# A change to a kernel

A Trainium2 kernel in raw Bass. Each change is traced through the code before it is run; then its result is given, and at the end why.

## The inputs

From the reference program:

~~~python
D_MODEL = 1024
BATCH = 1
SEQ = 256
DEPTH = 2
SSM_GROUPS = 32
SSM_GROUP_CH = 16
SSM_WIDTH = SSM_GROUPS * SSM_GROUP_CH
SSM_STATE = 64
DT_MIN = 0.001
DT_MAX = 0.1
N_HEADS = 8
HEAD_DIM = 64
ATTN_WIDTH = N_HEADS * HEAD_DIM
MOBA_BLOCK = 256
MOBA_TOPK = 3
Q_BLOCK = 128
ROPE_THETA = 10000.0
D_IN = SSM_WIDTH + 3 * ATTN_WIDTH + 2 * D_MODEL
N_GROUPS = 4
EXPERTS_PER_GROUP = 8
N_EXPERTS = N_GROUPS * EXPERTS_PER_GROUP
EXPERT_TOPK = 2
D_EXPERT = 512
EXPERT_ROWS = 256
NORM_EPS = 1e-6
kernel_name = "hybrid_s5_moba_hmoe_trunk"
~~~

The reference program's inputs, by name, type and shape:

~~~text
x: float32 [1, 256, 1024]
norm1_g: float32 [2, 1024]
w_in: float32 [2, 1024, 4096]
ssm_a_re: float32 [2, 32, 64]
ssm_a_im: float32 [2, 32, 64]
ssm_log_dt: float32 [2, 32]
ssm_b_re: float32 [2, 32, 64, 16]
ssm_b_im: float32 [2, 32, 64, 16]
ssm_c_re: float32 [2, 32, 16, 64]
ssm_c_im: float32 [2, 32, 16, 64]
ssm_d: float32 [2, 512]
w_glu: float32 [2, 512, 2048]
q_norm_g: float32 [2, 64]
k_norm_g: float32 [2, 64]
w_attn: float32 [2, 512, 1024]
w_out: float32 [2, 1024, 1024]
norm2_g: float32 [2, 1024]
router_w_group: float32 [2, 1024, 4]
router_b_group: float32 [2, 4]
router_w_expert: float32 [2, 1024, 32]
router_b_expert: float32 [2, 32]
w_gate_up: float32 [2, 32, 1024, 1024]
w_down: float32 [2, 32, 512, 1024]
~~~

## The kernel

This version passes the check below. Parts that the changes do not touch are left out, as marked.

~~~python
import math
from contextlib import ExitStack
import numpy as np
import concourse.bass as bass
from concourse import mybir
F32 = mybir.dt.float32
I32 = mybir.dt.int32
U32 = mybir.dt.uint32
ALU = mybir.AluOpType
ACT = mybir.ActivationFunctionType
AX = mybir.AxisListType
P = 128
DEPTH = 2
D = 1024
SEQ = 256
NT = SEQ // P
KC = D // P
HEADS, HD = 8, 64
GROUPS, GCH, NSTATE = 32, 16, 64
TILES = GROUPS * NSTATE // P
QUADS = TILES // 4
HALF = SEQ // 2
TW = HALF + 1
EXPERTS, EGROUPS, EPG = 32, 4, 8
FF = 512
SLOTS = 64
LANE = 32
TRIO = 3
UNITS = (EXPERTS + TRIO - 1) // TRIO
DUO = TRIO * (UNITS - 1)
UNIT_STEPS = 3 * UNITS
SLOT = 4096
RING = 9
OV_BLOCKS = 12
OV_PAIRS = OV_BLOCKS // 2
# ... lines 36 to 41 stand in the diff
ROUND15 = 1.5 * 2.0 ** 8
TWO_PI = 6.2831850
LOG2_E = 1.4426950408889634
LN2_HIGH = 0.693359375
LN2_LOW = 0.6931471805599453 - LN2_HIGH
GELU_C = 0.7978845608028654
GELU_CUBE = 0.044715
ATT_SCALE = HD ** -0.5
CONST = {}
_at = 0
for _name, _n in (("ident", P), ("ones", P), ("upto", P), ("causal", P), ("rope_a", NT * HD),
                  ("rope_b", NT * HD), ("slot", SLOTS), ("lane", P), ("expert", EXPERTS), ("egroup", EXPERTS),
                  ("step", TW), ("ov_limit", EXTRA), ("ov_block", OV_BLOCKS),
                  ("side", 2), ("gside", 2), ("odd_tile", 2), ("eps", 1), ("rank", EXPERTS), ("place", EXPERTS)):
    CONST[_name] = (_at, _at + _n)
    _at += _n
N_CONST = _at
VEC = {"norm1": (0, 8), "norm2": (8, 16), "skip": (16, 20), "a_re": (20, 36), "a_im": (36, 52)}
N_VEC = 52
def constants():
    c = np.zeros((P, N_CONST), np.float32)
    def put(name, value):
        a, b = CONST[name]
        c[:, a:b] = value
    row = np.arange(P)[:, None]
    col = np.arange(P)[None, :]
    put("ident", row == col)
    put("upto", row <= col)
    put("ones", 1.0)
    put("causal", np.where(col <= row, 0.0, -1e30))
    inv = (np.float32(10000.0) ** (-np.arange(0, HD, 2, dtype=np.float32) / np.float32(HD))).astype(np.float32)
    ang = np.arange(SEQ, dtype=np.float32)[:, None] * inv[None, :]
    cos, sin = np.cos(ang).astype(np.float32), np.sin(ang).astype(np.float32)
    a = np.concatenate([cos, cos], 1).reshape(NT, P, HD).transpose(1, 0, 2).reshape(P, -1)
    b = np.concatenate([-sin, sin], 1).reshape(NT, P, HD).transpose(1, 0, 2).reshape(P, -1)
    put("rope_a", a)
    put("rope_b", b)
    put("slot", 1 + np.arange(SLOTS))
    put("lane", 1 + np.arange(P) % LANE + LANE * (np.arange(P) < LANE))
    put("expert", np.arange(EXPERTS))
    put("egroup", 8 - EGROUPS + np.arange(EXPERTS) // EPG)
    put("step", np.arange(TW))
    put("ov_limit", SLOTS * np.arange(EXTRA))
    put("rank", TRIO - 1 - np.arange(EXPERTS) % TRIO)
    put("place", SLOT * (np.arange(EXPERTS) % TRIO))
    put("ov_block", np.arange(OV_BLOCKS) + 1)
    put("side", (row // NSTATE) == np.arange(2)[None, :])
    put("gside", (row // GCH) % 2 == np.arange(2)[None, :])
    put("odd_tile", (row // (2 * GCH)) % 2 == np.arange(2)[None, :])
    put("eps", EPS)
    return c
class Counted:
    def __init__(self, start, per):
        self.start, self.per, self.n = start, per, 0
    def add(self):
        self.n += 1
    def value(self):
        return self.start + self.n
    def next(self):
        self.add()
        return self.value()
    def close(self):
        assert self.n == self.per, (self.n, self.per)
def trunk(nc, x, norm1_g, w_in, ssm_a_re, ssm_a_im, ssm_log_dt, ssm_b_re, ssm_b_im, ssm_c_re, ssm_c_im,
          ssm_d, w_glu, q_norm_g, k_norm_g, w_attn, w_out, norm2_g, router_w_group, router_b_group,
          router_w_expert, router_b_expert, w_gate_up, w_down, consts, out):
    ctx = ExitStack()
    def sb(name, cols, dt=F32):
        return ctx.enter_context(nc.sbuf_tensor(name, [P, cols], dt))[:]
    per, ahead = {}, {}
    def signal(name, times=1, start=0):
        sem = ctx.enter_context(nc.semaphore(name))
        per[sem.name], ahead[sem.name] = times, start
        return sem
    def at(sem, rnd, k):
        return rnd * per[sem.name] + k + ahead[sem.name]
    def counted(sem, rnd):
        return Counted(at(sem, rnd, 0), per[sem.name])
    ps = ctx.enter_context(nc.psum_tensor("ps", [P, 8, 512], F32))[:]
    xs = sb("xs", NT * D).rearrange("p (t d) -> p t d", t=NT)
    hT_all = sb("hT", KC * SEQ)
    hT = hT_all.rearrange("p (k s) -> p k s", k=KC)
# ... lines 124 to 163 left out
    left = sb("left", EXPERTS)
    trio_tmp = sb("trio_tmp", NT * EXPERTS)
    trio_max = sb("trio_max", NT * UNITS)
    def const(name):
        a, b = CONST[name]
        return cst[:, a:b]
    def turned(name):
        a, b = VEC[name]
        return vec[:, a:b]
    pool_all = sb("pool_all", 11 * SLOT)
    def slot_cols(i):
        return pool_all[:, SLOT * i:SLOT * (i + 1)]
    def wide_slot(i):
        return slot_cols(i).rearrange("p (k n) -> p k n", n=D)
    def region(start):
        at_ = [start]
        def take(n):
            at_[0] += n
            return pool_all[:, at_[0] - n:at_[0]]
        return take
    a_ = region(4 * SLOT)
    turn_a = a_(2064).rearrange("p (h i t) -> p h i t", h=2, i=8)
    turn_b = a_(2064).rearrange("p (h i t) -> p h i t", h=2, i=8)
    b_tmp = a_(1024).rearrange("p (v i h) -> p v i h", v=4, i=TILES)
    b_exp = a_(1024).rearrange("p (r i g h) -> p r i g h", r=2, i=TILES, g=2)
    c_exp = a_(1024).rearrange("p (r q g s) -> p r q g s", r=2, q=QUADS, g=2)
    a_ = region(4 * SLOT)
    pre = a_(2048).rearrange("p (v i t) -> p v i t", v=4, i=4)
    post = a_(2048).rearrange("p (v i t) -> p v i t", v=4, i=4)
    wst = a_(1024).rearrange("p (v i t) -> p v i t", v=2, i=4)
    y1, y2, y3 = a_(128), a_(128), a_(128)
    qT = a_(1024).rearrange("p (c s) -> p c s", c=4)
    kT = a_(1024).rearrange("p (c s) -> p c s", c=4)
    probs = a_(1024)
    rope_tmp = a_(1024).rearrange("p (w n) -> p w n", w=2)
    rope_k_cols = a_(1024)
    vtok_cols = a_(1024)
    vtok = vtok_cols.rearrange("p (t n) -> p t n", t=NT)
    rms_inv = vtok_cols[:, 0:SEQ]
    exp_tmp = a_(128).rearrange("p (m n) -> p m n", m=4)
    one = a_(48).rearrange("p (m n) -> p m n", m=3)
    diag = a_(NT * P).rearrange("p (t s) -> p t s", t=NT)
    rope_tmp_k = rope_k_cols.rearrange("p (w n) -> p w n", w=2)
    squares = rope_k_cols.rearrange("p (t n) -> p t n", t=NT)
    a_ = region(7 * SLOT)
    uT = a_(1024).rearrange("p (q s) -> p q s", q=QUADS)
    att_gate = a_(2048).rearrange("p (u n) -> p u n", u=4)
    ssm_gate_ = a_(2048).rearrange("p (u n) -> p u n", u=4)
    mix_cols = a_(2048)
    glu_tmp = a_(1024).rearrange("p (u n) -> p u n", u=2)
    raw = mix_cols.rearrange("p (n c) -> p n c", n=4)
    mix = mix_cols.rearrange("p (t d) -> p t d", t=NT)
    junk = mix
    oT = hT[:, 0:4]
    a_ = region(9 * SLOT)
    b_lhs_cols = a_(2048)
    c_lhs_cols = a_(1536)
    cosT = a_(TILES * TW).rearrange("p (i t) -> p i t", i=TILES)
    sinT = a_(TILES * TW).rearrange("p (i t) -> p i t", i=TILES)
    edge = a_(32).rearrange("p (q r i) -> p q r i", q=QUADS, r=2)
    b_lhs = b_lhs_cols.rearrange("p (r o q s) -> p r o q s", r=2, o=2, q=QUADS)
    c_lhs = c_lhs_cols.rearrange("p (v q s) -> p v q s", v=3, q=QUADS)
    b_raw = b_lhs_cols[:, 0:512].rearrange("p (r i h) -> p r i h", r=2, i=TILES)
    c_raw = b_lhs_cols[:, 512:1024].rearrange("p (r q s) -> p r q s", r=2, q=QUADS)
    a_ = region(10 * SLOT + 3 * D)
    xT = xs.rearrange("p t (h c s) -> p t h c s", h=2, c=4)[:, :, 0]
    ybuf = xs.rearrange("p t (h n) -> p t h n", h=2)[:, :, 1]
    back = route_cols.rearrange("p (t s) -> p t s", t=NT)
    match = a_(256)
    pick = match
    backT = a_(256).rearrange("p (t s) -> p t s", t=NT)
    act_buf = rope_cols
    ffT = a_(512).rearrange("p (c s) -> p c s", c=4)
    x_rows = hT_all.rearrange("p (t k q) -> p t k q", t=NT, k=KC)
    x_cols = xs.rearrange("p t (q k) -> p t k q", k=KC)
    act_rows = ffT
    a_ = region(7 * SLOT)
    ov_sel = a_(OV_BLOCKS * NJ).rearrange("p (b j) -> p b j", b=OV_BLOCKS)
# ... lines 242 to 247 stand in the diff
    first_u = [signal(f"first_u{i}", 16) for i in range(2)]
    front_loads = [3, 3, 3, 2, 0, 0, 0, 0, 0, 1, 1]
    unit_loads = [UNITS // 2 + 3, UNITS + 2, UNITS + 1, UNITS, UNITS, UNITS - 1, UNITS - 1, UNITS - 1, UNITS - 2, UNITS // 2, 2]
    landed = [signal(f"landed{i}", 16 * (front_loads[i] + unit_loads[i])) for i in range(RING + 2)]
    tail_in = [signal(f"tail_in{n}", TRIO * 16) for n in range(7)]
    freed = signal("freed", 3)
    ov_landed = signal("ov_landed", 16 * 6 * OV_PAIRS)
    front_used = signal("front_used", FRONT_USES)
    unit_used = signal("unit_used", UNIT_STEPS, UNIT_STEPS)
    ov_used = signal("ov_used", 3 * OV_PAIRS, 1)
    stored = signal("stored", 64)
    act_order, std_ready, rstd_ready = signal("act_order"), signal("std_ready"), signal("rstd_ready", 2)
    x_turned, x_act, x_dve, router_ready = signal("x_turned", 4), signal("x_act", 3), signal("x_dve", 2), signal("router_ready")
    mid_std, mid_rstd = signal("mid_std", 2), signal("mid_rstd", 2)
    diag_ready, hT_mm, spread_mm, spread, hT_ready = signal("diag_ready", 2), signal("hT_mm", 4), signal("spread_mm"), signal("spread"), signal("hT_ready", 8)
    u_mm, uT_ready, k_mm = (signal(n) for n in ("u_mm", "uT_ready", "k_mm"))
    q_raw, k_raw, v_raw = (signal(n, 2) for n in ("q_raw", "k_raw", "v_raw"))
    rope_ready, qk_sq, qk_ss, qk_std = signal("rope_ready"), signal("qk_sq", 4), signal("qk_ss", 2), signal("qk_std", 2)
    qk_inv = signal("qk_inv", 2)
    q_roped, k_roped = signal("q_roped", 2), signal("k_roped", 2)
    qk_turned, qT_ready, kT_ready = signal("qk_turned", 2), signal("qT_ready", 2), signal("kT_ready", 2)
    scored, maxed, exped = signal("scored", 3), signal("maxed", 3), signal("exped", 16)
    p_turned, pT_ready, pv_done, o_ready = signal("p_turned", 3), signal("pT_ready", 6), signal("pv_done", 3), signal("o_ready", 3)
    normed = signal("normed", 6)
    bu_done, scanned, rotated, carried = signal("bu_done", 8), signal("scanned", 8), signal("rotated", 32), signal("carried", 4)
    saved, y_square = signal("saved", 4), signal("y_square", 16)
    y_done, y_ready, gelu_in, gelu_tanh, z_ready = (signal(n, 16 if n == "gelu_tanh" else 8) for n in ("y_done", "y_ready", "gelu_in", "gelu_tanh", "z_ready"))
    gate_mm, gate_out = signal("gate_mm", 6), signal("gate_out", 8)
    glu_mm, glu_tanh, glu_out = signal("glu_mm", 3), signal("glu_tanh", 4), signal("glu_out", 4)
    ya_mm, mixed = signal("ya_mm", 3), signal("mixed", 4)
    mixT_mm, mixT_act, mixT_dve = signal("mixT_mm", 4), signal("mixT_act", 2), signal("mixT_dve", 2)
    wo_done, x_mid, x_sum, x_new = signal("wo_done", 3), signal("x_mid", 4), signal("x_sum", 4), [signal(f"x_new{t}", 2) for t in range(NT)]
    vec_mm, vec_ready = signal("vec_mm"), signal("vec_ready")
    turn_ready, one_ready, turns_ready, tables_ready = signal("turn_ready"), signal("one_ready", 2), signal("turns_ready", 2), signal("tables_ready")
    sin_ready, half_ready = signal("sin_ready", 2), signal("half_ready", 2)
    f_ready, expanded = signal("f_ready"), signal("expanded", 4)
    bt_mm, ct_mm, b_ready, c_ready = signal("bt_mm"), signal("ct_mm"), signal("b_ready", 4), signal("c_ready", 3)
    logits_mm, group_max, group_exp, top_diff, top_exp = (signal(n, k) for n, k in (
        ("logits_mm", NT), ("group_max", 1), ("group_exp", 2), ("top_diff", 1), ("top_exp", 1)))
    assigned = signal("assigned", NT)
    pos_mm, routed, ov_listed = (signal(n) for n in ("pos_mm", "routed", "ov_listed"))
    spared = signal("spared", 2)
    x_rows_ready = signal("x_rows_ready", 2)
    dve_layer, dve_list = signal("dve_layer", 197), signal("dve_list", 25)
    settled = signal("settled")
    pool_layer = signal("pool_layer", 31)
    def pair_signals(prefix, pairs, gathers):
        s = {}
        s["match"] = signal(prefix + "match", gathers)
        for n in ("gathered", "xT"):
            s[n] = signal(prefix + n, 2 * gathers)
        for n in ("back", "tanh", "silu", "h", "ffT_mm", "backT_mm", "ffT", "backT", "y0_mm", "y0", "y1"):
            s[n] = signal(prefix + n, pairs)
        return s
    main, over = pair_signals("m_", UNITS, UNITS), pair_signals("ov_", OV_PAIRS, OV_PAIRS + 2)
    Y_BANK = (2, 2, 2, 2, 2, 2, 2, 7)
    GATE_BANK = (0, 1, 0, 1, 0, 3, 3, 3)
    GLU_BANK = (4, 6, 4, 6)
    WO_BANK = (4, 6)
    LOGIT_BANK = (4, 0)
    def wide(ap, axis, shape):
        return ap.unsqueeze(axis).to_broadcast([P] + list(shape))
    win_d = w_in.rearrange("l (k p) n -> l p k n", p=P)
    wattn_d = w_attn.rearrange("l (k p) n -> l p k n", p=P)
    wglu_d = w_glu.rearrange("l (k p) n -> l p k n", p=P)
    wout_d = w_out.rearrange("l (k p) n -> l p k n", p=P)
    wgu_d = w_gate_up.rearrange("l e (p k) n -> (l e) p k n", p=P)
    wdn_d = w_down.rearrange("l e (p k) n -> (l e) p k n", p=P)
    U0, V0, GS, GA = 0, D, 2 * D, 3 * D
    def flat(ap):
        return ap.rearrange("o p c n -> (o p) c n")
    def expert_part(index, i):
        if i >= 2 * TRIO:
            return flat(wdn_d[bass.ds(index, 1)])
        return flat(wgu_d[bass.ds(index, 1), :, 4 * (i // TRIO):4 * (i // TRIO) + 4, :])
# ... lines 323 to 330 stand in the diff
                sp.dma_start(wide_slot(i), flat(w[one_layer, :, k:k + 4, c:c + D])).then_inc(landed[i], 16)
            def load_glu(i, k):
                sp.dma_start(slot_cols(i).rearrange("p (k n) -> p k n", k=2),
                             flat(wglu_d[one_layer, :, k:k + 2, :])).then_inc(landed[i], 16)
            def load_layer(dst, src):
                sp.dma_start(dst, src).then_inc(layer_in, 16)
            def load_expert(i, index):
                sp.dma_start(wide_slot(i), expert_part(index, i)).then_inc(landed[i], 16)
            def load_setup(dst, src):
                sp.dma_start(dst, src).then_inc(setup_in, 16)
            if l:
                sp.wait_ge(unit_used, at(unit_used, l, -2))
            if l:
                load_rows(0, win_d, 0, U0)
                load_rows(1, win_d, 4, U0)
            else:
                for i in range(2):
                    sp.dma_start(wide_slot(i)[:, :, 0:512], flat(win_d[one_layer, :, 4 * i:4 * i + 4, 0:512])).then_inc(first_u[i], 16)
                sp.dma_start(cst[:, P:], consts[:, P:]).then_inc(const_in, 16)
                for i in range(2):
                    sp.dma_start(wide_slot(i)[:, :, 512:D], flat(win_d[one_layer, :, 4 * i:4 * i + 4, 512:D])).then_inc(landed[i], 16)
            for r, b in enumerate((ssm_b_re, ssm_b_im)):
                load_setup(b_raw[:, r], b[one_layer].rearrange("o (i g) s h -> (o g s) i h", g=2))
            for r, c in enumerate((ssm_c_re, ssm_c_im)):
                load_setup(c_raw[:, r], c[one_layer].rearrange("o (q g) h s -> (o g h) q s", q=QUADS))
            for w, g in enumerate((q_norm_g, k_norm_g)):
                load_setup(qk_gain[:, w], g[one_layer].to_broadcast([P, HD]))
            if l:
                sp.wait_ge(unit_used, at(unit_used, l, -1))
            load_rows(2, win_d, 0, V0)
            load_rows(3, win_d, 4, V0)
            load_layer(router_w[:, :, 0:4], router_w_group[one_layer].rearrange("o (k p) n -> (o p) k n", p=P))
            load_layer(router_w[:, :, 4:36], router_w_expert[one_layer].rearrange("o (k p) n -> (o p) k n", p=P))
            load_layer(router_b[:, 0:4], router_b_group[one_layer].to_broadcast([P, EGROUPS]))
            load_layer(router_b[:, 4:36], router_b_expert[one_layer].to_broadcast([P, EXPERTS]))
            sp.wait_ge(front_used, at(front_used, l, 1))
            load_rows(0, win_d, 0, GS)
            load_rows(1, win_d, 4, GS)
            sp.wait_ge(front_used, at(front_used, l, 2))
            load_rows(2, win_d, 0, GA)
            load_rows(3, win_d, 4, GA)
            sp.wait_ge(front_used, at(front_used, l, 3))
            load_glu(0, 0)
            load_glu(1, 2)
            sp.wait_ge(front_used, at(front_used, l, 4))
            sp.sem_inc(settled, 1)
            load_rows(2, wattn_d, 0, 0)
            load_expert(3, l * EXPERTS)
            sp.wait_ge(y_done, at(y_done, l, 8))
            load_rows(9, wout_d, 0, 0)
            load_rows(10, wout_d, 4, 0)
            sp.wait_ge(pv_done, at(pv_done, l, 3))
            sp.wait_ge(z_ready, at(z_ready, l, 8))
            sp.sem_inc(settled, 1)
            for i in range(4, 7):
                load_expert(i, l * EXPERTS + i % TRIO)
            sp.wait_ge(front_used, at(front_used, l, 5))
            sp.sem_inc(settled, 1)
            for i in range(2):
                load_expert(i, l * EXPERTS + i)
            sp.wait_ge(front_used, at(front_used, l, 6))
            sp.sem_inc(settled, 1)
            load_expert(2, l * EXPERTS + 2)
            sp.wait_ge(mixT_mm, at(mixT_mm, l, 4))
            sp.sem_inc(settled, 1)
            for i in range(7, 9):
                load_expert(i, l * EXPERTS + i % TRIO)
            sp.wait_ge(front_used, at(front_used, l, 7))
            sp.sem_inc(settled, 1)
            sp.dma_start(wide_slot(9), expert_part(l * EXPERTS + DUO, 0)).then_inc(landed[9], 16)
            sp.dma_start(wide_slot(10)[:, 0:3], expert_part(l * EXPERTS + DUO + 1, 0)[:, 0:3]).then_inc(landed[10], 16)
            def load_piece(i, index, a, b, sem):
                sp.dma_start(wide_slot(i)[:, a:b], expert_part(index, i)[:, a:b]).then_inc(sem, 16)
            duo, second = l * EXPERTS + DUO, l * EXPERTS + TRIO
            for n, (part, a, b) in enumerate(((0, 0, 1), (0, 1, 2), (0, 2, 4), (1, 0, 2), (1, 2, 4))):
                if n in (0, 1, 3):
                    sp.wait_ge(freed, at(freed, l, (1, 2, 0, 3)[n]))
                else:
# ... lines 409 to 441 left out
            sp.wait_ge(routed, at(routed, l, 1))
            sp.sem_inc(settled, 1)
            most = sp.value_load(ov_flag[0:1, 0:1], min_val=0, max_val=SEQ)
            with sp.If(most > 0):
                sp.wait_ge(ov_listed, at(ov_listed, l, 1))
                sp.wait_ge(over["match"], at(over["match"], l, 1))
                sp.sem_inc(settled, 1)
                sp.wait_ge(unit_used, at(unit_used, l, 3 * (UNITS - 1)))
                sp.sem_inc(settled, 1)
                with sp.Fori(0, OV_PAIRS) as i:
                    sp.wait_ge(ov_used, at(ov_used, l, i * 3))
                    for e in range(2):
                        expert = sp.value_load(ov_ids[0:1, bass.ds(i * 2 + e, 1)], min_val=0, max_val=EXPERTS - 1)
                        for part in range(3):
                            slot = TRIO * part + e
                            sp.dma_start(wide_slot(slot or 9), expert_part(l * EXPERTS + expert, slot)).then_inc(ov_landed, 16)
                sp.wait_ge(ov_used, at(ov_used, l, 3 * OV_PAIRS))
                sp.sem_inc(settled, 1)
            with sp.Else():
                sp.sem_inc(ov_landed, per[ov_landed.name])
            sp.nop()
            sp.wait_ge(unit_used, at(unit_used, l, 3 * (UNITS - 2) + 1))
            sp.sem_inc(settled, 1)
            for e in (1, 2):
                load_expert(e, last + e)
            for part in (1, 2):
                sp.wait_ge(unit_used, at(unit_used, l, 3 * (UNITS - 2) + part + 1))
                sp.sem_inc(settled, 1)
                for n, (a, b) in enumerate(((0, 2), (2, 3), (3, 4))):
                    if part == 2 and n == 2:
                        break
                    for e in range(TRIO):
                        load_piece(TRIO * part + e, last + e, a, b, tail_in[3 * part - 3 + n])
            for half in range(2):
                c = slice(512 * half, 512 * half + 512)
                for e in range(TRIO):
                    i = 2 * TRIO + e
                    sp.dma_start(wide_slot(i)[:, 3:4, c], expert_part(last + e, i)[:, 3:4, c]).then_inc(tail_in[5 + half], 16)
        for half in range(2):
            c = slice(512 * half, 512 * half + 512)
            for t in range(NT):
                sp.wait_ge(x_new[t], at(x_new[t], DEPTH - 1, half + 1))
            sp.dma_start(out.rearrange("o (t p) d -> p (o t) d", p=P)[:, :, c], xs[:, :, c]).then_inc(stored, 16)
        sp.wait_ge(stored, 16 * 2)
    @block.tensor
    def _(pe):
        def norm(n):
            for k in range(KC):
                if n and k % 4 == 0:
                    for t in range(NT):
                        pe.wait_ge(x_new[t], at(x_new[t], n - 1, k // 4 + 1))
                if n and k == 0:
                    pe.wait_ge(vec_ready, at(vec_ready, n, 1))
                for t in range(NT):
                    mm = pe.transpose(ps[:, k // 2, (k % 2) * SEQ + t * P:(k % 2) * SEQ + (t + 1) * P],
                                      xs[:, t, k * P:(k + 1) * P], const("ident"))
                if k % 2:
                    mm.then_inc(hT_mm, 1)
        def setup_vectors(n):
            pe.wait_ge(rows_in, at(rows_in, n, per[rows_in.name]))
            pe.sem_inc(settled, 1)
            pe.transpose(ps[:, 3 if n else 7, 0:N_VEC], rows[0:N_VEC, :],
                         const("ident")[0:N_VEC, 0:N_VEC]).then_inc(vec_mm, 1)
        def setup_inputs_matrix(l):
            pe.wait_ge(expanded, at(expanded, l, 4))
            pe.wait_ge(q_raw, at(q_raw, l, 2))
            pe.wait_ge(qk_sq, at(qk_sq, l, 2))
            for r in range(2):
                for q in range(QUADS):
                    mm = pe.transpose(ps[:, r, q * P:(q + 1) * P],
                                      b_exp[:, r, 4 * q:4 * q + 4].rearrange("p i g h -> p (i g h)"), const("ident"))
            mm.then_inc(bt_mm, 1)
        def setup_outputs_matrix(l):
            pe.wait_ge(k_raw, at(k_raw, l, 2))
            pe.wait_ge(qk_sq, at(qk_sq, l, 4))
            for r in range(2):
                for q in range(QUADS):
                    mm = pe.transpose(ps[:, 2 + r, q * P:(q + 1) * P],
                                      c_exp[:, r, q].rearrange("p g s -> p (g s)"), const("ident"))
# ... lines 521 to 526 stand in the diff
        for l in range(DEPTH):
            def weights(i, turn):
                pe.wait_ge(landed[i], at(landed[i], l, 16 * (turn + 1)))
            def project_u():
                for k in range(KC):
                    pe.wait_ge(hT_ready, at(hT_ready, l, k + 1))
                    if k % 4 == 0 and l:
                        weights(k // 4, 0)
                    elif k % 4 == 0:
                        pe.wait_ge(first_u[k // 4], 16)
                    for c in range(4):
                        mm = pe.matmul(ps[:, 4 + c // 2, (c % 2) * SEQ:(c % 2 + 1) * SEQ],
                                       wide_slot(k // 4)[:, k % 4, c * P:(c + 1) * P], hT[:, k],
                                       start=(k == 0 and c % 2 == 0), stop=(k == KC - 1), skip_group_check=True)
                mm.then_inc(u_mm, 1)
            def spread_rms():
                pe.wait_ge(diag_ready, at(diag_ready, l, 2))
                for t in range(NT):
                    mm = pe.matmul(ps[:, 6, t * P:(t + 1) * P], const("ones"), diag[:, t], start=True, stop=True)
                mm.then_inc(spread_mm, 1)
            def project_qk(which):
                if which == "q":
                    pe.wait_ge(hT_ready, at(hT_ready, l, KC))
                bank, slot, col = {"q": (0, 0, 512), "k": (2, 2, 0)}[which]
                for k in range(KC):
                    if k % 4 == 0:
                        weights(slot + k // 4, 0)
                    for t in range(NT):
                        mm = pe.matmul(ps[:, bank + t], hT[:, k, t * P:(t + 1) * P],
                                       wide_slot(slot + k // 4)[:, k % 4, col:col + 512], start=(k == 0), stop=(k == KC - 1))
                mm.then_inc(k_mm if which == "k" else front_used, 1)
            def project_v(t):
                if t == 0:
                    pe.wait_ge(uT_ready, at(uT_ready, l, 1))
                    pe.wait_ge(vec_ready, at(vec_ready, l, 1))
                for k in range(KC):
                    mm = pe.matmul(ps[:, 6 + t], hT[:, k, t * P:(t + 1) * P], wide_slot(2 + k // 4)[:, k % 4, 512:D],
                                   start=(k == 0), stop=(k == KC - 1))
                if t == NT - 1:
                    mm.then_inc(front_used, 1)
            def scan_input(k):
                half, q = divmod(k, 4)
                if k == 0:
                    pe.wait_ge(uT_ready, at(uT_ready, l, 1))
                if k == 0:
                    pe.wait_ge(b_ready, at(b_ready, l, 4))
                if k == 1:
                    pe.wait_ge(v_raw, at(v_raw, l, 2))
                if k >= 2:
                    pe.wait_ge(scanned, at(scanned, l, k - 1))
                for part in range(2):
                    for j in (0, 2, 1, 3):
                        r = slice(64 * (j // 2), 64 * (j // 2) + 64)
                        mm = pe.matmul(ps[:, 4 + 2 * (k % 2) + j // 2, (2 * part + j % 2) * P:(2 * part + j % 2 + 1) * P],
                                       b_lhs[r, part, j % 2, q], uT[r, q, half * HALF:(half + 1) * HALF],
                                       start=True, stop=True)
                mm.then_inc(bu_done, 1)
            def scan_output(k):
                q = k % 4
                if k == 0:
                    pe.wait_ge(c_ready, at(c_ready, l, 3))
                if 1 <= k < 7:
                    pe.wait_ge(y_ready, at(y_ready, l, k))
                pe.wait_ge(rotated, at(rotated, l, 4 * (k + 1)))
                for v in range(4):
                    for j in range(4):
                        mm = pe.matmul(ps[32 * j:32 * j + 32, Y_BANK[k], 0:P],
                                       c_lhs[:, (0, 1, 2, 2)[v], q, 32 * j:32 * j + 32], post[:, v, j],
                                       start=(v == 0), stop=(v == 3), skip_group_check=True)
                mm.then_inc(y_done, 1)
            def turn_heads(w):
                if w == 0:
                    pe.wait_ge(q_roped, at(q_roped, l, 2))
                    pe.wait_ge(gate_out, at(gate_out, l, 5))
                else:
                    pe.wait_ge(k_roped, at(k_roped, l, 2))
                    pe.wait_ge(qT_ready, at(qT_ready, l, 2))
                for t in range(NT):
                    for c in range(4):
# ... lines 606 to 721 left out
            def turn_x(t, half):
                pe.wait_ge(x_mid, at(x_mid, l, 2 * t + half + 1))
                for c in range(4 * half, 4 * half + 4):
                    bank = 1 if t and c >= 6 else 2 * t + half
                    mm = pe.transpose(ps[:, bank, (c % 4) * P:(c % 4 + 1) * P], xs[:, t, c * P:(c + 1) * P], const("ident"))
# ... lines 727 to 746 left out
            def keep_x(t):
                for half in range(2):
                    pe.matmul(ps[:, 4 + 2 * t + half], const("ident"), xs[:, t, 512 * half:512 * half + 512],
# ... lines 750 to 971 left out
    def _(act):
# ... lines 973 to 982 left out
        def norm_squares(n):
            for t in range(NT):
                act.activation(junk[:, t], xs[:, t], ACT.Square, accum_out=ssq[:, t:t + 1]).then_inc(act_order, 1)
# ... lines 986 to 1001 left out
        act.wait_ge(x_in, 32)
        norm_squares(0)
        for l in range(DEPTH):
# ... lines 1005 to 1114 left out
            def x_square(t, half):
                c = slice(512 * half, 512 * half + 512)
                act.activation(rope_cols, xs[:, t, c], ACT.Square, accum_out=mid_ss[:, t, half:half + 1]).then_inc(act_order, 1)
# ... lines 1118 to 1170 left out
            for half in range(2):
                act.wait_ge(x_sum, at(x_sum, l, 2 * half + 1))
                act.copy(xs[:, 0, 512 * half:512 * half + 512], ps[:, 4 + half]).then_inc(x_new[0], 1)
# ... lines 1174 to 1178 left out
    def _(ve):
# ... lines 1180 to 1222 left out
            ve.tensor_scalar(p, r, 1.0 / math.factorial(7), None, ALU.mult).then_inc(dve_layer, 1)
            ve.wait_ge(dve_layer, S.next())
            for m in range(6, 0, -1):
                ve.scalar_tensor_tensor(p, p, 1.0 / math.factorial(m), r, ALU.add, ALU.mult).then_inc(dve_layer, 1)
                ve.wait_ge(dve_layer, S.next())
            return ve.scalar_tensor_tensor(out, p, 1.0, power, ALU.add, ALU.mult)
        def take_vectors(n):
            ve.wait_ge(vec_mm, at(vec_mm, n, 1))
            ve.tensor_copy(vec, ps[:, 3 if n else 7, 0:N_VEC]).then_inc(vec_ready, 1)
            ve.wait_ge(vec_ready, at(vec_ready, n, 1))
        def setup_first(n, S):
            ve.wait_ge(dt_in, at(dt_in, n, 16))
            exp(S, log_dt, log_dt, GROUPS).then_inc(dve_layer, 1)
            ve.wait_ge(dve_layer, S.next())
            a_re, a_im = turned("a_re"), turned("a_im")
            steps = log_dt.rearrange("p (i g) -> p i g", g=2)
            for g in range(2):
                ve.tensor_copy(dt_[64 * g:64 * g + 64], steps[64 * g:64 * g + 64, :, g]).then_inc(dve_layer, 1)
                ve.wait_ge(dve_layer, S.next())
            ve.tensor_tensor(sc0, a_re, dt_, ALU.mult).then_inc(dve_layer, 1)
            ve.wait_ge(dve_layer, S.next())
            ve.tensor_tensor(theta, a_im, dt_, ALU.mult).then_inc(dve_layer, 1)
            ve.wait_ge(dve_layer, S.next())
            ve.tensor_scalar(turns_lo, theta, float(1.0 / (2.0 * np.pi)), None, ALU.mult).then_inc(dve_layer, 1)
            ve.wait_ge(dve_layer, S.next())
            ve.tensor_scalar(sc1, turns_lo, ROUND, ROUND, ALU.add, ALU.subtract).then_inc(dve_layer, 1)
            ve.wait_ge(dve_layer, S.next())
            ve.tensor_tensor(turns_lo, turns_lo, sc1, ALU.subtract).then_inc(dve_layer, 1)
            ve.wait_ge(dve_layer, S.next())
            ve.tensor_scalar(turns_hi, turns_lo, ROUND15, ROUND15, ALU.add, ALU.subtract).then_inc(dve_layer, 1)
            ve.wait_ge(dve_layer, S.next())
            ve.tensor_tensor(turns_lo, turns_lo, turns_hi, ALU.subtract).then_inc(dve_layer, 1)
            ve.wait_ge(dve_layer, S.next())
            ve.tensor_tensor(one[:, 0], turns_hi, turns_lo, ALU.add).then_inc(turn_ready, 1)
            ve.tensor_tensor(den, a_re, a_re, ALU.mult).then_inc(dve_layer, 1)
            ve.wait_ge(dve_layer, S.next())
            ve.tensor_tensor(sc1, a_im, a_im, ALU.mult).then_inc(dve_layer, 1)
            ve.wait_ge(dve_layer, S.next())
            ve.tensor_tensor(den, den, sc1, ALU.add).then_inc(dve_layer, 1)
            ve.wait_ge(dve_layer, S.next())
            ve.reciprocal(den, den).then_inc(dve_layer, 1)
            ve.wait_ge(dve_layer, S.next())
            exp(S, decay, sc0, TILES).then_inc(dve_layer, 1)
            ve.wait_ge(dve_layer, S.next())
            ve.wait_ge(one_ready, at(one_ready, n, 2))
            ve.tensor_tensor(one[:, 2], one[:, 2], one[:, 2], ALU.mult).then_inc(dve_layer, 1)
            ve.wait_ge(dve_layer, S.next())
            ve.tensor_scalar(one[:, 2], one[:, 2], -2.0, 1.0, ALU.mult, ALU.add).then_inc(dve_layer, 1)
            ve.wait_ge(dve_layer, S.next())
            ve.tensor_tensor(a_bar_re, decay, one[:, 2], ALU.mult).then_inc(dve_layer, 1)
            ve.wait_ge(dve_layer, S.next())
            ve.tensor_tensor(a_bar_im, decay, one[:, 1], ALU.mult).then_inc(dve_layer, 1)
            ve.wait_ge(dve_layer, S.next())
            ve.tensor_scalar(sc0, a_bar_re, 1.0, None, ALU.subtract).then_inc(dve_layer, 1)
            ve.wait_ge(dve_layer, S.next())
            ve.tensor_tensor(f_re, sc0, a_re, ALU.mult).then_inc(dve_layer, 1)
            ve.wait_ge(dve_layer, S.next())
            ve.tensor_tensor(sc1, a_bar_im, a_im, ALU.mult).then_inc(dve_layer, 1)
            ve.wait_ge(dve_layer, S.next())
            ve.tensor_tensor(f_re, f_re, sc1, ALU.add).then_inc(dve_layer, 1)
            ve.wait_ge(dve_layer, S.next())
            ve.tensor_tensor(f_re, f_re, den, ALU.mult).then_inc(dve_layer, 1)
            ve.wait_ge(dve_layer, S.next())
            ve.tensor_tensor(f_im, a_bar_im, a_re, ALU.mult).then_inc(dve_layer, 1)
            ve.wait_ge(dve_layer, S.next())
            ve.tensor_tensor(sc1, sc0, a_im, ALU.mult).then_inc(dve_layer, 1)
            ve.wait_ge(dve_layer, S.next())
            ve.tensor_tensor(f_im, f_im, sc1, ALU.subtract).then_inc(dve_layer, 1)
            ve.wait_ge(dve_layer, S.next())
            ve.tensor_tensor(f_im, f_im, den, ALU.mult).then_inc(f_ready, 1)
        def setup_second(n, S):
            for h in range(2):
                ve.wait_ge(half_ready, at(half_ready, n, h + 1))
                b = turn_b[:, h]
                ins = ve.tensor_scalar(cosT[:, 8 * h:8 * h + 8], b, -2.0, 1.0, ALU.mult, ALU.add)
                if h == 0:
                    ins.then_inc(dve_layer, 1)
                    ve.wait_ge(dve_layer, S.next())
                else:
                    ins.then_inc(tables_ready, 1)
                    ve.wait_ge(sin_ready, at(sin_ready, n, 2))
# ... lines 1304 to 1309 stand in the diff
            L = counted(dve_layer, l)
            for ap, value in ((glog[:, :, 0:8 - EGROUPS], -BIG), (ov_slot, -1.0), (ov_weight, 0.0), (chosen[:, TRIO * (UNITS - 1):], 1.0)):
                ve.memset(ap, value).then_inc(dve_layer, 1)
                ve.wait_ge(dve_layer, L.next())
            setup_first(l, L)
            ve.wait_ge(spread_mm, at(spread_mm, l, 1))
            ve.tensor_copy(rms_inv, ps[:, 6, 0:SEQ]).then_inc(spread, 1)
            ve.wait_ge(spread, at(spread, l, 1))
            ve.wait_ge(u_mm, at(u_mm, l, 1))
            ve.tensor_tensor(uT, ps[:, 4:6].rearrange("p b (q s) -> p (b q) s", q=2), wide(rms_inv, 1, [QUADS, SEQ]),
                             ALU.mult).then_inc(uT_ready, 1)
            angles(L, 0)
            angles(L, 1)
            setup_second(l, L)
            def head_rms(w):
                ve.wait_ge(qk_sq, at(qk_sq, l, 2 * w + 2))
                ve.tensor_reduce(head_ss[:, 2 * w:2 * w + 2], squares.rearrange("p t (h d) -> p t h d", h=HEADS), AX.X,
                                 ALU.add).then_inc(qk_ss, 1)
                ve.wait_ge(qk_std, at(qk_std, l, w + 1))
                ve.reciprocal(head_ss[:, 2 * w:2 * w + 2], head_rs[:, 2 * w:2 * w + 2]).then_inc(qk_inv, 1)
            head_rms(0)
            head_rms(1)
            def scan(k):
                half, q = divmod(k, 4)
                tiles = slice(4 * q, 4 * q + 4)
                b = 4 + 2 * (k % 2)
                ve.wait_ge(bu_done, at(bu_done, l, k + 1))
                cs, sn = (x[:, tiles, 0:HALF].rearrange("p (b j) t -> p b j t", b=2) for x in (cosT, sinT))
                re, im = (ps[:, b:b + 2, r * SEQ:(r + 1) * SEQ].rearrange("p b (j t) -> p b j t", j=2) for r in range(2))
                out4 = [pre[:, v].rearrange("p (b j) t -> p b j t", b=2) for v in range(4)]
                if k > 0:
                    ve.wait_ge(scanned, at(scanned, l, k))
                for o, x, table in ((0, re, cs), (1, im, sn), (2, im, cs), (3, re, sn)):
                    ve.tensor_tensor(out4[o], x, table, ALU.mult).then_inc(dve_layer, 1)
                    L.add()
                ve.wait_ge(dve_layer, L.value() - 2)
                ve.tensor_tensor(pre[:, 0], pre[:, 0], pre[:, 1], ALU.add).then_inc(dve_layer, 1)
                ve.wait_ge(dve_layer, L.next() - 1)
                ve.tensor_tensor(pre[:, 2], pre[:, 2], pre[:, 3], ALU.subtract).then_inc(dve_layer, 1)
                ve.wait_ge(dve_layer, L.next())
                if k > 0:
                    ve.wait_ge(rotated, at(rotated, l, 4 * k))
                if 0 < k <= 4:
                    ve.wait_ge(saved, at(saved, l, k))
                if half:
                    ve.wait_ge(carried, at(carried, l, q + 1))
                for j in range(4):
                    for r in range(2):
                        first = 0.0 if half == 0 else carry[:, r, 4 * q + j:4 * q + j + 1]
                        ins = ve.tensor_tensor_scan(wst[:, r, j], decay[:, 4 * q + j:4 * q + j + 1].to_broadcast([P, HALF]),
                                                    pre[:, 2 * r, j], first, ALU.mult, ALU.add)
                ins.then_inc(scanned, 1)
            def skip(k):
                half, q = divmod(k, 4)
                ve.wait_ge(y_done, at(y_done, l, k + 1))
                if k > 0:
                    ve.wait_ge(z_ready, at(z_ready, l, k))
                ve.scalar_tensor_tensor(y1, uT[:, q, half * HALF:(half + 1) * HALF], turned("skip")[:, q:q + 1],
                                        ps[:, Y_BANK[k], 0:P], ALU.mult, ALU.add).then_inc(y_ready, 1)
            def softmax_in(b):
                ve.wait_ge(scored, at(scored, l, b + 1))
                if b > 0:
                    ve.wait_ge(pv_done, at(pv_done, l, b))
                bank = (0, 2, 0)[b]
                flat_ps = ps[:, bank:bank + 2].rearrange("p b n -> p (b n)")
                if b == 0:
                    v, w = (z.rearrange("p (s k) -> p s k", s=8) for z in (probs, flat_ps))
                    ve.tensor_tensor(v, w, wide(const("causal"), 1, [8, P]), ALU.add).then_inc(dve_layer, 1)
                    ve.wait_ge(dve_layer, L.next())
                    ve.tensor_reduce(row_max, v, AX.X, ALU.max).then_inc(dve_layer, 1)
                    ve.wait_ge(dve_layer, L.next())
                    n = 8
                else:
                    v, w = (z.rearrange("p (s c k) -> p s c k", s=4, c=2) for z in (probs, flat_ps))
                    ve.tensor_copy(v[:, :, 0], w[:, :, 0]).then_inc(dve_layer, 1)
                    ve.wait_ge(dve_layer, L.next())
                    ve.tensor_tensor(v[:, :, 1], w[:, :, 1], wide(const("causal"), 1, [4, P]), ALU.add).then_inc(dve_layer, 1)
                    ve.wait_ge(dve_layer, L.next())
                    ve.tensor_reduce(row_max[:, 0:4], probs.rearrange("p (s k) -> p s k", s=4), AX.X, ALU.max).then_inc(dve_layer, 1)
# ... lines 1389 to 1445 left out
            def residual(t, half):
# ... lines 1447 to 1451 left out
                ve.scalar_tensor_tensor(xs[:, t, c], ps[:, WO_BANK[t] + half], 0.5, xs[:, t, c], ALU.mult, ALU.add).then_inc(x_mid, 1)
# ... lines 1453 to 1634 left out
            for _ in range(4):
# ... lines 1636 to 1729 left out
            for half in range(2):
                ve.wait_ge(x_sum, at(x_sum, l, 2 * half + 2))
                ve.tensor_copy(xs[:, 1, 512 * half:512 * half + 512], ps[:, 6 + half]).then_inc(x_new[1], 1)
# ... lines 1733 to 1737 left out
    def _(pool):
# ... lines 1739 to 1854 left out
~~~

## The check

Each version is built for the chip and then run in the instruction-level simulator with its race detector on. The run must end, and the outputs must be finite and agree with the reference within bounds. A version can fail by a data race, a semaphore race, a deadlock, NaN or inf, wrong values, a read of memory that it has not written, or a refusal by the build. The simulator fills memory that was never written with NaN and refuses most reads of bytes that still belong to an earlier tile.

## Change 1, to the kernel above

~~~diff
--- before.py
+++ after.py
@@ -36,6 +36,7 @@
 EXTRA = SEQ // SLOTS
 NJ = EXTRA * EXPERTS
 FRONT_USES = 7
+WARM = 5
 EPS = 1e-6
 BIG = 3.0e38
 ROUND = 1.5 * 2.0 ** 23
@@ -242,6 +243,7 @@
     ov_tmp = a_(OV_BLOCKS * NJ).rearrange("p (b j) -> p b j", b=OV_BLOCKS)
     ov_on, ov_cum, ov_v = a_(NJ), a_(NJ), a_(NJ)
     ov_at = a_(OV_BLOCKS)
+    zeroed = signal("zeroed")
     const_in, x_in = signal("const_in", 16), signal("x_in", 32)
     layer_in = signal("layer_in", 5 * 16)
     rows_in, setup_in, dt_in = signal("rows_in", 5 * 16), signal("setup_in", 6 * 16), signal("dt_in", 16)
@@ -323,8 +325,8 @@
     block = ctx.enter_context(nc.Block())
     @block.sync
     def _(sp):
+        sp.dma_start(xs, x.rearrange("o (t p) d -> p (o t) d", p=P)).then_inc(x_in, 16)
         sp.dma_start(const("ident"), consts[:, 0:P]).then_inc(x_in, 16)
-        sp.dma_start(xs, x.rearrange("o (t p) d -> p (o t) d", p=P)).then_inc(x_in, 16)
         for l in range(DEPTH):
             one_layer = bass.ds(l, 1)
             def load_rows(i, w, k, c):
@@ -521,6 +523,9 @@
             mm.then_inc(ct_mm, 1)
         pe.sem_inc(unit_used, ahead[unit_used.name])
         pe.sem_inc(ov_used, ahead[ov_used.name])
+        pe.wait_ge(zeroed, 1)
+        for _ in range(WARM):
+            pe.matmul(ps[:, 6], hT_all[:, 0:P], hT_all[:, P:P + 512], start=True, stop=True)
         pe.wait_ge(x_in, 32)
         norm(0)
         setup_vectors(0)
@@ -1304,6 +1309,7 @@
                     ve.wait_ge(tables_ready, at(tables_ready, n, 1))
         take_vectors(0)
         norm_turned(0, turned("norm1"))
+        ve.memset(hT_all[:, 0:P + 512], 0.0).then_inc(zeroed, 1)
         ve.wait_ge(const_in, 16)
         norm_scale(0)
         for l in range(DEPTH):
~~~

### Trace

1. The hunks in order.
 - Hunk 1: new constant `WARM = 5`.
 - Hunk 2: new semaphore `zeroed`, from `signal("zeroed")`, so per = 1 and ahead = 0.
 - Hunk 3: on the sync queue the `xs` load now precedes the `ident` load; both increment `x_in`.
 - Hunk 4: on the tensor queue, before `pe.wait_ge(x_in, 32)` and `norm(0)`, a wait `zeroed >= 1`, then five matmuls into `ps[:, 6]` reading `hT_all[:, 0:128]` and `hT_all[:, 128:640]`.
 - Hunk 5: on the vector queue, after `take_vectors(0)` and `norm_turned(0, turned("norm1"))`, a memset of `hT_all[:, 0:640]` that increments `zeroed`.

2. Do `WARM` and the new name collide or run short? `WARM` is read only by `for _ in range(WARM)`. `zeroed` takes one more semaphore. The printed signal list is long and an exact total is not formed here; growth is one.

3. Can the DMA swap let a reader start early? The two loads each add 16, and the printed readers, tensor and scalar, wait `x_in >= 32`. That value needs both loads complete, in whichever order they land. The Trainium skill's page "DMA: Bandwidth & Descriptors" says the full count is what proves landing, and 32 is the full count of both. The swap closes on `pe.wait_ge(x_in, 32)` and `act.wait_ge(x_in, 32)`.

4. Are the new operands legal? `hT_all` has KC * SEQ = 8 * 256 = 2048 fp32 columns, so 0:640 is inside. The stationary operand is [128, 128], the moving one [128, 512], and the output is [128, 512] fp32, which is 2 KiB, one bank. `start=True, stop=True` on each of the five makes each its own group, all from the same engine. The memset is fp32 in SBUF on the vector engine. All legal.

5. Who meets `zeroed >= 1`? The only increment in the diff, for a name that did not exist before, is the memset's `.then_inc(zeroed, 1)`. Its count starts at 0. So the tensor queue stands at `pe.wait_ge(zeroed, 1)` until the vector queue reaches the memset. Is everything ahead of the memset on the vector queue free of the tensor engine?

6. The vector queue before the memset first runs `take_vectors(0)`. With n = 0 its first line is `ve.wait_ge(vec_mm, at(vec_mm, n, 1))`. `signal("vec_mm")` has per 1 and ahead 0, so the value is 0 * 1 + 1 + 0 = 1. The wait is for `vec_mm >= 1`.

7. Who raises `vec_mm` to 1? The transpose in `setup_vectors(n)`: `pe.transpose(ps[:, 3 if n else 7, 0:N_VEC], ...).then_inc(vec_mm, 1)`. Its first call is `setup_vectors(0)`, two statements after `pe.wait_ge(x_in, 32)`, and so after `pe.wait_ge(zeroed, 1)`. The only tensor instructions ahead of the new wait in that place are `pe.sem_inc(unit_used, ...)` and `pe.sem_inc(ov_used, ...)`, which touch neither semaphore.

8. Is there any schedule that escapes? Tensor: `wait zeroed >= 1` (0), then five matmuls, `norm(0)`, `setup_vectors(0)` giving `vec_mm` = 1. Vector: `wait vec_mm >= 1` (0), then the copy, `norm_turned`, the memset giving `zeroed` = 1. Each side's increment sits behind its own wait in a single in-order instruction stream. This is raw code with explicit streams, so nothing moves the memset earlier. The cycle holds at the first trip, with both counts at 0, before any layer of the loop runs. No timing of DMAs changes it.

9. Does `norm_turned` matter too? Its body is left out. Its place before the memset also puts the memset after work that by its name belongs to the normalisation, and `project_u` later reads `hT[:, k]`, whose columns 0:640 the memset covers. If `norm_turned` writes `hT`, zeros would replace k = 0, 1 and half of k = 2. That cannot be settled from the printed lines, and it would be met only past the wait of step 6.

10. Would bank 6 be a problem? `spread_rms` writes `ps[:, 6, ...]` and the vector engine reads it after `spread_mm`; the warm matmuls precede these on the tensor queue, and matmuls complete in program order according to the Trainium skill's page "TensorE: Matmul & The Clock Gate". This closes, though it is never reached.

11. Weighing: the swap, shapes and bank are harmless; the possible overwrite of `hT` is later and uncertain. The circular wait between `zeroed` and `vec_mm` is certain on every schedule and comes first. The forecast is that the tensor and vector engines block at their first waits, the others then starve, and the run does not end.

Verdict before the run: it deadlocks (chance of passing: 2 in 100).

### Result

The version deadlocked.

~~~text
DeadlockException: Deadlock detected!
simulate(): machine quiescent with 49 timeline(s) still parked — deadlock:
  core 0 I-5393: parked on SemWait { wait: SyncWait { sync_type: semaphore, id: 199, ant_name: Some("turn_ready"), wait_mode: sem_ge_imm, wait_value: Some(1), wait_reg: None }, receive_overhead_ns: 8 }
  core 0 I-5979: parked on SemWait { wait: SyncWait { sync_type: semaphore, id: 197, ant_name: Some("vec_mm"), wait_mode: sem_ge_imm, wait_value: Some(1), wait_reg: None }, receive_overhead_ns: 7 }
  core 0 I-72: parked on SemWait { wait: SyncWait { sync_type: semaphore, id: 129, ant_name: Some("front_used"), wait_mode: sem_ge_imm, wait_value: Some(1), wait_reg: None }, receive_overhead_ns: 0 }
[cut]
~~~

## Trying a fix

Steps 7 and 8 found this fault: I-5979, parked on `vec_mm` >= 1, is the vector side of their cycle. The memset has to raise `zeroed` before `take_vectors(0)`; there it also precedes the `hT` writes feared in step 9.

~~~diff
--- before.py
+++ after.py
@@ -1308,7 +1308,7 @@
                     ve.wait_ge(sin_ready, at(sin_ready, n, 2))
                     ve.wait_ge(tables_ready, at(tables_ready, n, 1))
+        ve.memset(hT_all[:, 0:P + 512], 0.0).then_inc(zeroed, 1)
         take_vectors(0)
         norm_turned(0, turned("norm1"))
-        ve.memset(hT_all[:, 0:P + 512], 0.0).then_inc(zeroed, 1)
         ve.wait_ge(const_in, 16)
         norm_scale(0)
~~~

The memset needs nothing from the tensor queue, so `zeroed` reaches 1, the five matmuls run and `setup_vectors(0)` raises `vec_mm`. Later writes to `hT` likely wait for `hT_mm`, whose transposes follow the warm matmuls, which waited for the memset; that orders both the overwrite and the reads. No count changes. The remaining risk is a left-out line that writes `hT` or touches bank 6 without such a wait, which seems small. Chance of passing: 93 in 100.

The patched version passed the check.

The pass confirms that the cycle is gone; the patched version was not run on a chip. The patch cures the fault by order alone and keeps the five warm matmuls, the memset and the load swap. It gives up nothing printed. None of those hunks was tested alone. The forecast guessed at left-out lines when it had the later `hT` writes wait for `hT_mm`; the pass agrees with that but does not show those lines.

## Why change 1 failed

The rule comes from the code: two in-order streams must not each wait for an increment that the other issues only behind its own wait. The printed part of the message shows the wait on `vec_mm`; the tensor queue's wait on `zeroed` is read from the code. Before the change, the tensor queue reached `setup_vectors(0)` without waiting, in the printed lines, for anything from the vector queue, so `vec_mm` could rise. A chip would hang as well (not run); the Trainium skill's page "Debugging Trainium Hangs" names unsatisfiable semaphore waits as a cause.

The trace in hindsight. Steps 5 to 8 decided it, and they hold. Step 9 rested on the left-out body of `norm_turned` and left open whether the late memset would overwrite `hT`; its column count is right (640 = 256 + 256 + 128). The deadlock comes before that point, so the runs do not settle it. The patched version has the memset ahead of `norm_turned`, so zeros written after that helper cannot arise there. Its pass also agrees, for the simulator only, with steps 2, 3, 4 and 10 on the semaphore, the load swap, the operands and bank 6.

To carry over. When a new wait is put early on one engine's queue, find its increment and list every wait ahead of that increment on the other queue; none may depend on work that sits behind the new wait.
